# A change to a kernel

A Trainium2 kernel in raw Bass for eight cores. Each change is traced through the code before it is run; then its result is given, and at the end why.

## The inputs

From the reference program:

~~~python
D_MODEL = 1024
BATCH = 1
SEQ = 2048
DEPTH = 1
CHUNK = 64
D_MIX = D_MODEL
D_ATTN = D_MIX // 2
D_LRU = D_MIX - D_ATTN
N_ATTN_HEADS = 8
HEAD_DIM = D_ATTN // N_ATTN_HEADS
N_LRU_BLOCKS = 8
LRU_BLOCK = D_LRU // N_LRU_BLOCKS
LRU_CONV_W = 4
LRU_C = 8.0
LEFT_CHUNKS = 8
BAND = (LEFT_CHUNKS + 1) * CHUNK
MAX_REL = 128
N_REL = (CHUNK - 1) + MAX_REL + 1
D_FF = 2816
FFN_CONV_W = 3
D_IN = 3 * D_ATTN + 2 * D_LRU
ALPHA = (2 * DEPTH) ** 0.25
BETA = (8 * DEPTH) ** -0.25
LN_EPS = 1e-5
NEG_INF = -1e30
kernel_name = "hymba_rglru_chunkattn_convffn_deepnorm"
~~~

The reference program's inputs, by name, type and shape, before any split over the cores:

~~~text
x: float32 [1, 2048, 1024]
ln_in_g: float32 [1024]
ln_in_b: float32 [1024]
w_in: float32 [1, 1024, 2560]
b_in: float32 [1, 2560]
rel_bias: float32 [1, 8, 192]
lru_conv_w: float32 [1, 4, 512]
lru_conv_b: float32 [1, 512]
lru_w_a: float32 [1, 8, 64, 64]
lru_b_a: float32 [1, 512]
lru_w_x: float32 [1, 8, 64, 64]
lru_b_x: float32 [1, 512]
lru_lambda: float32 [1, 512]
w_out: float32 [1, 1024, 1024]
b_out: float32 [1, 1024]
ln1_g: float32 [1, 1024]
ln1_b: float32 [1, 1024]
ffn_w_up: float32 [1, 1024, 5632]
ffn_b_up: float32 [1, 5632]
ffn_conv_w: float32 [1, 3, 5632]
ffn_conv_b: float32 [1, 5632]
ffn_w_down: float32 [1, 2816, 1024]
ffn_b_down: float32 [1, 1024]
ln2_g: float32 [1, 1024]
ln2_b: float32 [1, 1024]
~~~

## The kernel

This version passes the check below. Parts that the changes do not touch are left out, as marked.

~~~python
from contextlib import ExitStack
import numpy as np
import concourse.bass as bass
from concourse import mybir
F32 = mybir.dt.float32
F32R = mybir.dt.float32r
ALU = mybir.AluOpType
ACT = mybir.ActivationFunctionType
AX = mybir.AxisListType
P = 128
CORES = 8
T, D = 2048, 1024
KD = D // P
OWN = T // CORES
HALO = 2
Q = OWN + HALO
DA = 512
# ... lines 18 to 20 left out
FF = 2816
NF = FF // P
EPS = 1e-5
# ... lines 24 to 27 left out
CW, FW = 4, 3
# ... lines 29 to 35 left out
PLAIN = 3
UNITS = NBLK * NA
OWN_AT = BLOCKS[-1][1] - Q
# ... lines 39 to 42 left out
COLS = {}
# ... lines 44 to 47 left out
    _at += _n
NCOLS = _at
JOB_XL, JOB_GATES = 0, 4
CHUNKS = [("k", 0), ("k", 1), ("k", 2), ("g", 0), ("g", 1), ("g", 2), ("g", 3), ("q", 0), ("q", 1), ("q", 2),
          ("q", 3), ("k", 3)]
JOB_CHUNK = list(range(5, 17))
JOB_V = [17, 18, 19, 20]
JOB_OUT = 21
JOB_FFN = 29
# ... lines 57 to 63 stand in the diff
for _kind, _c in CHUNKS:
    GROUPS += [(_kind, _c, 0), (_kind, _c, 1)] if _kind == "k" else [(_kind, _c, 0)]
    GROUP_END.append(len(GROUPS))
V_GROUP = len(GROUPS)
GROUPS += [("v", _j, 0) for _j in range(KT)]
SPLIT_GROUPS = [sum(k != "g" for k, _, _ in GROUPS[:g]) for g in range(len(GROUPS) + 1)]
PROJECT = [("gate", 18), ("w", 6), ("chunk", 0), ("group", 0), ("group", 1), ("w", 7), ("gate", 19),
           ("chunk", 1), ("group", 2), ("group", 3), ("w", 8), ("root", 4), ("u", 16), ("u", 17), ("u", 18), ("u", 19),
           ("scan", 16), ("scan", 17), ("scan", 18), ("scan", 19), ("zero", 0),
# ... lines 73 to 89 left out
def attend_at(u):
    h, half = divmod(u - 6, 2)
    return (h, half) if 0 <= h < HEADS else None
# ... lines 93 to 97 left out
R_HT = 0
R_WXL = R_HT + 2 * KD * 896 * 4
R_LRU = R_WXL + 32768
R_Z = R_LRU + 36864
ZP = D + 8
# ... lines 103 to 109 left out
class Places:
# ... lines 111 to 114 left out
    def at(self, offset, name, shape, dt=F32):
        return self.nc.alloc_sbuf_tensor_at(name, [P, *shape], dt, offset=self.base + offset)
    def little(self, name, shape, dt=F32):
        offset = self.small
        self.small += (int(np.prod(shape)) * 4 + 31) // 32 * 32
        return self.at(offset, name, shape, dt)
class Own:
    def __init__(self, eng, sem):
        self.eng, self.sem, self.n = eng, sem, 0
    def did(self, instruction):
        instruction.then_inc(self.sem, 1)
        self.n += 1
    def wait(self):
        self.eng.wait_ge(self.sem, self.n)
def f32(x):
    return x.bitcast(F32)
def three_passes(pe, out, w_hi, w_lo, x_hi, x_lo, start, stop):
    pe.matmul(out, w_hi, x_hi, start=start, stop=False)
    pe.matmul(out, w_hi, x_lo, start=False, stop=False)
    return pe.matmul(out, w_lo, x_hi, start=False, stop=stop)
def program(nc, io, out):
    stack = ExitStack()
    sem = lambda name, n=None: (stack.enter_context(nc.semaphore(name)) if n is None else
                                [stack.enter_context(nc.semaphore(f"{name}{i}")) for i in range(n)])
    m = Places(nc)
    pair = [stack.enter_context(nc.psum_tensor(f"pair{i}", [P, 1024], F32)) for i in range(4)]
    bank = lambda b: pair[b // 2][:, 512 * (b % 2):512 * (b % 2) + 512]
    hT_hi = m.at(R_HT, "hT_hi", [KD, 896], F32R)
    hT_lo = m.at(R_HT + KD * 896 * 4, "hT_lo", [KD, 896], F32R)
    wxl_hi = m.at(R_WXL, "wxl_hi", [KD, DA], F32R)
    wxl_lo = m.at(R_WXL + 16384, "wxl_lo", [KD, DA], F32R)
    decay = m.at(R_LRU, "decay", [NA, 512])
    inflow = m.at(R_LRU + 8192, "inflow", [NA, 512])
    state = m.at(R_LRU + 16384, "state", [NA, 512])
    xc = [m.at(o, f"xc{i}", [512]) for i, o in enumerate((R_LRU + 24576, R_LRU + 26624, R_RING + 12288))]
    xc_hi = m.at(R_LRU + 28672, "xc_hi", [2, 512], F32R)
    xc_lo = m.at(R_LRU + 32768, "xc_lo", [2, 512], F32R)
    z = m.at(R_Z, "z", [7, ZP])
    raw = m.at(R_RAW, "raw", [RAW_SLOTS, D])
# ... lines 154 to 156 left out
    gain0 = m.at(R_ROWS, "gain0", [D])
    shift0 = m.at(R_ROWS + 4096, "shift0", [D])
    xl = m.at(R_XL, "xl", [2, CW - 1 + 512])
    halo = m.at(R_XH, "halo", [D])
    gw_hi = m.at(R_GW, "gw_hi", [NA, 2, P], F32R)
    gw_lo = m.at(R_GW + 4096, "gw_lo", [NA, 2, P], F32R)
    keys2 = m.at(R_WXL, "keys2", [HEADS, KEYS], F32R)
    mask = m.at(R_WXL + HEADS * KEYS * 4, "mask", [KEYS], F32R)
    valid_raw = m.at(R_XL, "valid_raw", [KEYS])
    wv_hi = m.at(R_LRU, "wv_hi", [KD, DA], F32R)
    wv_lo = m.at(R_LRU + 16384, "wv_lo", [KD, DA], F32R)
    q_both = m.at(R_Z + ZP * 4, "q_both", [HEADS, Q], F32R)
    q_rest = m.at(R_Z + ZP * 4 + HEADS * Q * 4, "q_rest", [HEADS, Q], F32R)
    gl = m.at(R_Z + ZP * 4 + 2 * HEADS * Q * 4, "gl", [NA, Q])
    b_out = m.at(R_LRU + 32768, "b_out", [D])
# ... lines 172 to 180 left out
    near_a = m.at(R_LRU + 32768, "near_a", [4, NEAR])
    near_b = m.at(R_GW + 4736, "near_b", [3, NEAR])
    near_c = m.at(R_LRU + 30336, "near_c", [NEAR])
    near_hi = m.at(R_Z + ZP * 4 + 2 * HEADS * Q * 4, "near_hi", [2, NEAR], F32R)
    near_lo = m.at(R_Z + ZP * 4 + 2 * HEADS * Q * 4 + 2 * NEAR * 4, "near_lo", [2, NEAR], F32R)
    near = [near_a[:, h, :] for h in range(4)] + [near_b[:, h, :] for h in range(3)] + [near_c[:, :]]
    PTB = (KT * Q * 4 + 31) // 32 * 32
    pT_hi = [m.at(o, f"probsT_hi{i}", [KT, Q], F32R) for i, o in enumerate((R_LRU, R_HT + 41088))]
    pT_lo = [m.at(o + PTB, f"probsT_lo{i}", [KT, Q], F32R) for i, o in enumerate((R_LRU, R_HT + 41088))]
    probs = m.at(R_LRU + 14464, "probs", [3, WIN])
    y_hi = m.at(R_HT + 24576, "y_hi", [KD, Q], F32R)
    y_lo = m.at(R_HT + 24576 + KD * Q * 4, "y_lo", [KD, Q], F32R)
    wo_at = [R_HT, R_HT + 8192, R_HT + 16384, R_LRU + 22144] + [R_WXL + 8192 * i for i in range(4)]
    wo_hi = [m.at(o, f"wo_hi{k}", [D], F32R) for k, o in enumerate(wo_at)]
    wo_lo = [m.at(o + 4096, f"wo_lo{k}", [D], F32R) for k, o in enumerate(wo_at)]
    gain1 = m.at(R_LRU + 32768, "gain1", [D])
    shift1 = m.at(R_Z + ZP * 4, "shift1", [D])
    h1T_hi = m.at(R_LRU, "h1T_hi", [KD, Q], F32R)
    h1T_lo = m.at(R_LRU + KD * Q * 4, "h1T_lo", [KD, Q], F32R)
    ffn_at = [R_RING + 8192 * s for s in range(3)] + [R_HT + 8192 * s for s in range(7)] + [R_GW]
    ffn_hi = [m.at(o, f"ffn_hi{s}", [D], F32R) for s, o in enumerate(ffn_at)]
    ffn_lo = [m.at(o + 4096, f"ffn_lo{s}", [D], F32R) for s, o in enumerate(ffn_at)]
    b_down = m.at(R_WXL, "b_down", [D])
    gain2 = m.at(R_WXL + 4096, "gain2", [D])
# ... lines 205 to 212 stand in the diff
    cols = m.little("cols", [NCOLS])
    mask_sel = m.little("mask_sel", [3, P], F32R)
    rate = m.little("rate", [4, NA])
    soft = m.little("softplus_tmp", [4, NA])
    tail = m.little("conv_tail", [NA, CW - 1])
    carry = m.little("carry", [NA])
    stats = m.little("stats", [3, 12])
    mean_var = m.little("mean_var", [3, 2])
    z_shift = m.little("z_shift", [3, 1])
    conv0 = m.little("conv_bias", [2, NA])
    xl_bias = m.little("xl_bias", [2, NA])
# ... lines 224 to 229 stand in the diff
        return cols[:, COLS[name] + i:COLS[name] + i + 1]
    def z_slot(t):
        return halo[:, :] if t == HALO_TILE else z[:, SLOT[t], 0:D]
    def x_slot(t):
        return 7 if t == HALO_TILE else SLOT[t]
    def rows(t):
        return HALO if t == HALO_TILE else P
    def rows_of(half):
        return slice(HD * half, HD * half + HD)
    def cols_of(at, name, i):
        return cols[at, COLS[name] + i:COLS[name] + i + 1]
    def halo_at(h):
        return slice(HB * h + HQ - HALO, HB * h + HQ)
    def job_place(j):
# ... lines 244 to 255 left out
        if j < JOB_FFN:
            return wo_hi[j - JOB_OUT][:, :], wo_lo[j - JOB_OUT][:, :]
        s = (j - JOB_FFN) % FFN_SLOTS
        return ffn_hi[s][:, :], ffn_lo[s][:, :]
    consts_in, ident_in, rows_in, b_out_in, near_in, near_a_in, near_c_in, valid_in, out_stored = map(sem, (
        "consts_in", "ident_in", "rows_in", "b_out_in", "near_in", "near_a_in", "near_c_in", "valid_in",
        "out_stored"))
    x_in, raw_in = sem("x_in", 8), sem("raw_in", RAW_SLOTS)
    w_hi_done, w_lo_dve, w_lo_pool = map(sem, ("w_hi_done", "w_lo_dve", "w_lo_pool"))
    (var_ready, rstd_ready, z_coef, z_ready, z1_ready, turned, h_hi_done, h_part_done, h_lo_done, h_plain_done, b0_split, xl_done, xl_in, xl_ready,
     conv_done, xc_hi_done, xc_lo_done, gates_done, gate_act_done, recur_ready, root_done, u_done,
     scan_done) = map(sem, (
        "var_ready", "rstd_ready", "z_coef", "z_ready", "z1_ready", "turned", "h_hi_done", "h_part_done", "h_lo_done",
# ... lines 269 to 277 stand in the diff
        "attended", "out_hi", "out_lo", "y_lru_hi", "y_lru_lo"))
    (mixed, half_mixed, summed, var1, rstd1, h1_ready, h1_turned, h1_hi, h1_lo, up_done, up_in, up_ready, conv1_done,
     gelu_done, product_done, hid_hi_done, hid_lo_done, down_done, carried2, var2, rstd2, y_ready) = map(sem, (
        "mixed", "half_mixed", "summed", "var1", "rstd1", "h1_ready", "h1_turned", "h1_hi", "h1_lo", "up_done",
        "up_in", "up_ready", "conv1_done", "gelu_done", "product_done", "hid_hi_done", "hid_lo_done",
        "down_done", "carried2", "var2", "rstd2", "y_ready"))
    own_act, own_dve, own_pool = map(sem, ("own_act", "own_dve", "own_pool"))
    def weight_scale(j):
        return SCALE if j in JOB_CHUNK and CHUNKS[JOB_CHUNK.index(j)][0] == "q" else 1.0
    def wait_low(eng, j):
        if j in POOL_JOBS:
            eng.wait_ge(w_lo_pool, sum(i in POOL_JOBS for i in range(j + 1)))
        else:
            eng.wait_ge(w_lo_dve, sum(i not in POOL_JOBS for i in range(j + 1)))
    def wait_place(eng, j):
# ... lines 293 to 299 left out
        elif j in JOB_V:
            eng.wait_ge(y_lru_done, NA)
        elif JOB_OUT <= j < JOB_OUT + 4:
            eng.wait_ge(proj_done, len(GROUPS))
        elif JOB_OUT + 4 <= j < JOB_FFN:
            eng.wait_ge(scored, NU)
        elif j >= JOB_FFN:
            f = j - JOB_FFN
# ... lines 308 to 313 left out
    def wait_used(eng, f):
        t, part = divmod(f, 3)
        if part < 2:
            eng.wait_ge(up_done, 2 * t + part + 1)
        else:
            eng.wait_ge(down_done, t + 1)
# ... lines 320 to 365 left out
    def group_out(g):
        kind, c, part = GROUPS[g]
# ... lines 368 to 370 left out
    RES = [z_slot(14), z_slot(15), halo[:, :]]
    with stack, nc.Block() as block:
        @block.sync
        def _(sp):
# ... lines 375 to 418 left out
            sp.wait_ge(carried, 3)
# ... lines 420 to 424 left out
            for j in range(JOB_OUT + 3, JOB_FFN):
# ... lines 426 to 429 left out
            for j in range(JOB_FFN, JOB_FFN + 6):
                load_job(j)
            sp.wait_ge(mixed, 3)
            for dst, name in ((b_down, "ffn_b_down"), (gain2, "ln2_g"), (shift2, "ln2_b")):
                sp.dma_start(dst[:, :], io[name].partition_broadcast(P)).then_inc(rows_in, 16)
            sp.dma_start(ffn_vec[:, :, :], io["ffn_vectors"]).then_inc(rows_in, 16)
            for j in range(JOB_FFN + 6, JOBS):
                load_job(j)
            sp.wait_ge(y_ready, 1)
            sp.dma_start(out[bass.ts(0, P), :], RES[0]).then_inc(out_stored, 16)
            for half in range(2):
                at = bass.ts(half, D // 2)
                sp.wait_ge(y_ready, 2 + half)
                sp.dma_start(out[bass.ts(1, P), at], RES[1][:, at]).then_inc(out_stored, 16)
            sp.wait_ge(out_stored, 48)
        @block.gpsimd
        def _(pool):
            own = Own(pool, own_pool)
# ... lines 448 to 453 stand in the diff
                own.wait()
                return g.tensor_tensor(out=rstd[0:r, i, :], in0=var_eps[0:r, i, :], in1=minus_half[0:r, :],
                                       op=ALU.pow)
            def norm_of(n):
                t = NORM_ORDER[n]
                r, i = rows(t), n % 3
                pool.wait_ge(var_ready, n + 1)
                own.did(root_var(r, i))
                own.wait()
                g.tensor_scalar(z_shift[0:r, i, :], mean_var[0:r, i, 0:1], rstd[0:r, i, :], -1.0,
                                ALU.mult, ALU.mult).then_inc(z_coef, 1)
            def weights_lo(j):
                hi, lo = job_place(j)
                pool.wait_ge(w_hi_done, j + 1)
                g.tensor_tensor(out=lo, in0=raw[:, j % RAW_SLOTS, :], in1=f32(hi), op=ALU.subtract
                                ).then_inc(w_lo_pool, 1)
            def h_low(b, k):
# ... lines 471 to 474 left out
                g.tensor_scalar(hT_lo[:, k, h_cols(b)], h_part[:, i % 2, 0:BLOCKS[b][1]], 1.0,
                                col("b0", k), ALU.mult, ALU.add).then_inc(h_lo_done, 1)
            def xl_head(s):
# ... lines 478 to 482 left out
                if at_start:
                    own.did(g.tensor_scalar(xl[:, slot, 0:CW - 1], tail[:, c, :], col("keep", at_start[0]),
                                            1.0, ALU.mult, ALU.mult))
                else:
                    own.did(g.tensor_copy(xl[:, slot, 0:CW - 1], tail[:, c, :]))
                pool.wait_ge(xl_in, s + 1)
                for o, i in STARTS[b]:
                    if o:
                        before = xl[:, slot, o:o + CW - 1]
                        own.did(g.tensor_scalar(before, before, col("keep", i), 1.0, ALU.mult, ALU.mult))
                own.wait()
                g.tensor_copy(tail[:, c, :], xl[:, slot, n:n + CW - 1]).then_inc(xl_ready, 1)
                pool.wait_ge(xl_ready, s + 1)
            def xc_low(s):
# ... lines 497 to 499 left out
                g.tensor_tensor(out=xc_lo[:, s % 2, 0:n], in0=xc[s % 3][:, 0:n],
                                in1=f32(xc_hi[:, s % 2, 0:n]), op=ALU.subtract).then_inc(xc_lo_done, 1)
# ... lines 502 to 529 left out
            for stage, i in PROJECT:
# ... lines 531 to 534 left out
                if stage == "zero":
# ... lines 536 to 540 left out
                    own.wait()
# ... lines 542 to 546 left out
                    own.wait()
# ... lines 548 to 557 left out
            def tables(heads, loaded, count):
                pool.wait_ge(loaded, count)
                for h in heads:
                    own.did(g.tensor_scalar(near[h], near[h], col("far", h), None, ALU.subtract))
                    own.wait()
                    step = g.memset(near[h][0:CHUNK, NEAR - CHUNK:NEAR], NEG)
                step.then_inc(near_ready, 1)
            pool.wait_ge(near_in, 32)
            g.tensor_scalar(near_halo[0:HQ, :], near_halo[0:HQ, :],
                            cols[0:HQ, COLS["far_halo"]:COLS["far_halo"] + 1], None, ALU.subtract
                            ).then_inc(near_ready, 1)
            tables((4, 5, 6), near_in, 32)
            tables((0, 1, 2, 3), near_a_in, 16)
            def split_near(h):
# ... lines 572 to 575 left out
                if h == 0:
                    pool.wait_ge(near_ready, 3)
                if h == HEADS - 1:
                    pool.wait_ge(near_ready, 4)
                own.did(g.tensor_copy(near_hi[:, h % 2, :], near[h]))
                own.wait()
                g.tensor_tensor(out=near_lo[:, h % 2, :], in0=near[h], in1=f32(near_hi[:, h % 2, :]),
                                op=ALU.subtract).then_inc(near_split, 1)
            def norm_probs(u):
                r = HQ if u == 0 else P
                pool.wait_ge(recip_done, u + 1)
# ... lines 587 to 590 left out
            for u in range(ATT_STEPS + 1):
# ... lines 592 to 601 left out
                if 3 <= u <= 2 * HEADS + 1 and u % 2 == 1:
# ... lines 603 to 607 left out
                    cols_h = slice(HALO * h, HALO * h + HALO)
                    g.tensor_copy(pT_hi[h % 2][:, 0:5, 0:HALO], hp_hi[:, :, cols_h]).then_inc(halo_copied, 1)
                    g.tensor_copy(pT_lo[h % 2][:, 0:5, 0:HALO], hp_lo[:, :, cols_h]).then_inc(halo_copied, 1)
            for i in range(3):
                pool.wait_ge(var1, i + 1)
                root_var(ROWS1[i][0], i).then_inc(rstd1, 1)
            def cut_up(t):
                for part in range(2):
                    pool.wait_ge(up_in, 2 * t + part + 1)
                    edge = up[:, part, t % 2, 0:HALO]
                    g.tensor_scalar(edge, edge, col("keep", CORES - 1), 1.0, ALU.mult, ALU.mult
# ... lines 619 to 627 stand in the diff
            def weights_hi(j):
                hi, _ = job_place(j)
                act.wait_ge(raw_in[j % RAW_SLOTS], 16 * (j // RAW_SLOTS + 1))
                wait_place(act, j)
                nc.scalar.activation(hi, raw[:, j % RAW_SLOTS, :], ACT.Copy, scale=weight_scale(j)
                                     ).then_inc(w_hi_done, 1)
            def h_high(b, k):
                i = KD * b + k
# ... lines 636 to 638 left out
                bias = 0.0 if b < PLAIN else col("b0", k)
                nc.scalar.activation(hT_hi[:, k, h_cols(b)], turn_bank(i)[:, 0:BLOCKS[b][1]], ACT.Identity,
                                     scale=col("g0", k), bias=bias).then_inc(h_hi_done, 1)
            def xl_evacuate(s):
# ... lines 643 to 647 left out
                if s < NA:
                    extra = bank(2 + s % 2)[:, n:n + 1]
                    own.did(nc.scalar.activation(xl_bias[:, 0, c:c + 1], extra, ACT.Identity,
                                                 bias=col("b_in", 3 * NA + c)))
                    own.did(nc.scalar.activation(conv0[:, 0, c:c + 1], extra, ACT.Identity,
                                                 scale=col("taps", NA * (CW - 1) + c), bias=conv0[:, 1, c:c + 1]))
                    own.wait()
                late = int(b >= PLAIN)
                bias = col("b_in", 3 * NA + c) if late else xl_bias[:, 0, c:c + 1]
                nc.scalar.activation(xl[:, s % 2, CW - 1:CW - 1 + n], bank(2 + s % 2)[:, 0:n], ACT.Identity,
                                     bias=bias).then_inc(xl_in, 1)
# ... lines 659 to 661 left out
                nc.scalar.activation(xc[s % 3][:, 0:n], bank(2 + s % 2)[:, 0:n], ACT.Identity,
                                     scale=col("taps", NA * (CW - 1) + c), bias=conv0[:, late, c:c + 1]
                                     ).then_inc(xc_in, 1)
            def gates(s):
# ... lines 666 to 669 left out
                own.did(nc.scalar.activation(r, r, ACT.Tanh, scale=0.5, bias=col("b_a", c)))
                nc.scalar.activation(i, i, ACT.Tanh, scale=0.5, bias=col("b_x", c))
                own.wait()
# ... lines 673 to 677 left out
                nc.scalar.activation(decay[:, c, 0:n], r, ACT.Exp, scale=rt(0), bias=rt(0))
                nc.scalar.activation(state[:, c, 0:n], r, ACT.Exp, scale=rt(1), bias=rt(1))
                nc.scalar.activation(r, r, ACT.Tanh, scale=rt(2), bias=rt(2)).then_inc(gate_act_done, 1)
            def root(b):
# ... lines 682 to 684 left out
                for i in range(b0 // OWN, (b0 + n - 1) // OWN + 1):
                    at = slice(max(OWN * i - b0, 0), min(OWN * i + OWN - b0, n))
                    step = nc.scalar.activation(state[:, :, at], state[:, :, at], ACT.Sqrt, scale=col("alive", i))
                step.then_inc(root_done, 1)
            def normalise(n):
# ... lines 690 to 693 left out
                nc.scalar.activation(a, a, ACT.Identity, scale=rstd[0:r, i, :], bias=z_shift[0:r, i, :]
# ... lines 695 to 700 left out
            nc.scalar.activation(soft[:, 1, :], soft[:, 0, :], ACT.Exp, scale=-1.0).then_inc(soft_act, 1)
# ... lines 702 to 727 left out
            def project_high(gr):
                kind, c, part = GROUPS[gr]
# ... lines 730 to 736 left out
                if kind == "q":
                    for half in range(2):
                        at, h = rows_of(half), 2 * c + half
                        step = nc.scalar.activation(q_both[at, h, :], src[at, :], ACT.Identity,
                                                    bias=cols_of(at, "b_in", c))
                if kind == "g":
                    step = nc.scalar.activation(gl[:, c, :], src, ACT.Gelu_apprx_tanh,
                                                bias=col("b_in", 4 * NA + c))
# ... lines 745 to 747 left out
            for stage, i in PROJECT:
# ... lines 749 to 752 left out
                if stage == "y_lru":
                    act.wait_ge(valid_in, 16)
                    act.wait_ge(mask_done, 1)
                    nc.scalar.activation(mask[0:1, :], valid_raw[0:1, :], ACT.Copy).then_inc(valid_done, 1)
# ... lines 757 to 762 left out
            act.wait_ge(y_lru_done, NA)
            act.wait_ge(proj_done, len(GROUPS))
            nc.scalar.activation(y_hi[:, NA:KD, :], gl[:, :, :], ACT.Copy).then_inc(y_lru_hi, 1)
            def exponent(u):
# ... lines 767 to 770 left out
                nc.scalar.activation(probs[0:r, u % 3, :], pair[u % 2][0:r, S0:S0 + WIN], ACT.Exp,
                                     bias=neg_max[0:r, u % 3, :], accum_out=total[0:r, u % 3, :]
                                     ).then_inc(exp_done, 1)
            def split_high(u):
                act.wait_ge(probs_turned, u + 1)
                if u == 0:
                    nc.scalar.activation(hp_hi[:, :, :], pair[2][:, 0:5 * HQ].rearrange("p (j q) -> p j q", j=5),
# ... lines 778 to 782 left out
                nc.scalar.activation(pT_hi[h % 2][:, 1 + i:6 + i, HALO + P * i:HALO + P * (i + 1)],
                                     pair[2][:, 0:WIN].rearrange("p (j q) -> p j q", j=5), ACT.Copy
                                     ).then_inc(split_hi, 1)
            for u in range(ATT_STEPS + 1):
# ... lines 787 to 790 left out
                if (h := out_at(u)) is not None:
                    rows_h = slice(HD * (h % 2), HD * (h % 2) + HD)
                    act.wait_ge(attended, h + 1)
                    nc.scalar.activation(y_hi[rows_h, h // 2, :], bank(6 + h % 2)[rows_h, 0:Q], ACT.Identity,
                                         bias=cols[rows_h, COLS["b_in"] + 2 * NA + h // 2:
# ... lines 796 to 798 left out
            for f in range(3):
                weights_hi(JOB_FFN + f)
            for i, (r, c0, _) in enumerate(ROWS1):
                act.wait_ge(h1_turned, i + 1)
                nc.scalar.activation(h1T_hi[:, :, c0:c0 + r],
                                     pair[3][:, 0:KD * r].rearrange("p (k t) -> p k t", k=KD), ACT.Copy
                                     ).then_inc(h1_hi, 1)
            for f in range(3, 6):
                weights_hi(JOB_FFN + f)
            def hidden_high(t):
                act.wait_ge(product_done, t + 1)
                if t >= HID:
                    act.wait_ge(down_done, t - HID + 1)
                nc.scalar.activation(hid_hi[:, t % HID, :], conv[:, 1, t % 2, :], ACT.Copy
                                     ).then_inc(hid_hi_done, 1)
            act.wait_ge(rows_in, 128)
            for t in range(NF):
                for part in range(2):
                    act.wait_ge(up_done, 2 * t + part + 1)
                    if t >= 2:
                        act.wait_ge(conv1_done, 2 * (t - 2) + part + 1)
                    nc.scalar.activation(up[:, part, t % 2, :], bank((2 * t + part) % 4)[:, 0:Q], ACT.Identity,
                                         bias=ffn_vec[:, FW + 1, t + part * NF:t + part * NF + 1]
                                         ).then_inc(up_in, 1)
                    if t + 2 < NF:
                        weights_hi(JOB_FFN + 3 * (t + 2) + part)
                act.wait_ge(conv1_done, 2 * t + 2)
                gate = conv[:, 1, t % 2, :]
                nc.scalar.activation(gate, gate, ACT.Gelu_apprx_tanh).then_inc(gelu_done, 1)
# ... lines 828 to 833 stand in the diff
            v = nc.vector
            def weights_lo(j):
                hi, lo = job_place(j)
                if j in POOL_JOBS:
                    return
                dve.wait_ge(w_hi_done, j + 1)
                src = raw[:, j % RAW_SLOTS, :]
                if weight_scale(j) == 1.0:
                    step = v.tensor_tensor(out=lo, in0=src, in1=f32(hi), op=ALU.subtract)
                else:
                    step = v.scalar_tensor_tensor(lo, src, weight_scale(j), f32(hi), ALU.mult, ALU.subtract)
                step.then_inc(w_lo_dve, 1)
            def mean_and_var(src, r, i, ready):
                own.did(v.bn_stats(stats[0:r, i, 0:6], src[:, 0:D // 2]))
                own.did(v.bn_stats(stats[0:r, i, 6:12], src[:, D // 2:D]))
                own.wait()
                v.bn_aggr(mean_var[0:r, i, :], stats[0:r, i, :]).then_inc(ready, 1)
            def layer_norm(a, r, i, gain, shift, ready, n, done):
                dve.wait_ge(ready[0], n)
                own.did(v.scalar_tensor_tensor(a, a, mean_var[0:r, i, 0:1], gain[0:r, :], ALU.subtract, ALU.mult))
                own.wait()
                dve.wait_ge(ready[1], n)
                v.scalar_tensor_tensor(a, a, rstd[0:r, i, :], shift[0:r, :], ALU.mult, ALU.add
                                       ).then_inc(done, 1)
            def stats_of(n):
# ... lines 859 to 864 left out
                mean_and_var(z_slot(t)[0:rows(t), :], rows(t), n % 3, var_ready)
            def h_partial(b, k):
# ... lines 867 to 869 left out
                if b < PLAIN:
                    v.scalar_tensor_tensor(hT_lo[:, k, h_cols(b)], turn_bank(i)[:, 0:n], col("g0", k),
                                           f32(hT_hi[:, k, h_cols(b)]), ALU.mult, ALU.subtract
# ... lines 873 to 876 left out
                v.scalar_tensor_tensor(h_part[:, i % 2, 0:n], turn_bank(i)[:, 0:n], col("g0", k),
                                       f32(hT_hi[:, k, h_cols(b)]), ALU.mult, ALU.subtract
                                       ).then_inc(h_part_done, 1)
            def convolve(s):
# ... lines 881 to 883 left out
                dve.wait_ge(xc_in, s + 1)
                dve.wait_ge(xl_ready, s + 1)
                for k in range(CW - 1):
                    if k:
                        own.wait()
                    step = v.scalar_tensor_tensor(dst, xl[:, s % 2, k:k + n], col("taps", NA * k + c), dst,
                                                  ALU.mult, ALU.add)
                    if k < CW - 2:
                        own.did(step)
# ... lines 893 to 897 left out
            def gated(s):
# ... lines 899 to 905 left out
                v.scalar_tensor_tensor(state[:, c, 0:n], state[:, c, 0:n], 1.0, bank(4 + s % 2)[:, 0:n],
                                       ALU.add, ALU.mult).then_inc(recur_ready, 1)
            def scan(s):
# ... lines 909 to 916 left out
                if b < NBLK - 1:
                    own.did(step)
                    own.wait()
                    step = v.tensor_copy(carry[:, c:c + 1], state[:, c, n - 1:n])
                step.then_inc(scan_done, 1)
            def chain(instruction):
                own.did(instruction)
                own.wait()
            def biases():
# ... lines 926 to 932 left out
                half = cols[:, COLS["b_a"]:COLS["b_x"] + NA]
                v.tensor_scalar(half, half, 0.5, None, ALU.mult).then_inc(rates_ready, 1)
# ... lines 935 to 957 left out
            v.scalar_tensor_tensor(soft[:, 0, :], lam, -1.0, lam, ALU.mult, ALU.max).then_inc(soft_act, 1)
# ... lines 959 to 969 left out
            v.tensor_scalar(z1, z1, rstd[:, 1, :], z_shift[:, 1, :], ALU.mult, ALU.add).then_inc(z1_ready, 1)
# ... lines 971 to 996 left out
            def project_low(gr):
                kind, c, part = GROUPS[gr]
# ... lines 999 to 1021 left out
            for stage, i in PROJECT:
# ... lines 1023 to 1035 left out
                if stage == "res" and i:
# ... lines 1037 to 1040 left out
                    own.wait()
                    dve.wait_ge(res_row, 1)
                    v.tensor_tensor(out=a, in0=a, in1=b_out[0:r, :], op=ALU.add).then_inc(carried, 1)
                if stage == "y_lru":
                    dve.wait_ge(proj_hi, GROUP_END[LAST_G])
                    dve.wait_ge(scan_done, UNITS)
                    for c in range(NA):
                        v.tensor_tensor(out=gl[:, c, :], in0=gl[:, c, :],
                                        in1=state[:, c, OWN_AT:OWN_AT + Q], op=ALU.mult).then_inc(y_lru_done, 1)
# ... lines 1050 to 1056 left out
            def maximum(u):
# ... lines 1058 to 1060 left out
                if u == 0:
                    dve.wait_ge(near_ready, 1)
                    own.did(v.tensor_tensor(out=sc[:, WIN - NEAR:WIN], in0=sc[:, WIN - NEAR:WIN],
                                            in1=near_halo[0:HQ, :], op=ALU.add))
                    own.wait()
                v.tensor_reduce(neg_max[0:r, u % 3, :], sc, AX.X, ALU.max, negate=True
                                ).then_inc(max_done, 1)
            def invert_total(u):
                r = HQ if u == 0 else P
                dve.wait_ge(exp_done, u + 1)
                v.reciprocal(inv_total[0:r, u % 3, :], total[0:r, u % 3, :]).then_inc(recip_done, 1)
            def split_low(u):
# ... lines 1073 to 1080 left out
                v.tensor_tensor(out=dst, in0=pair[2][:, 0:n].rearrange("p (j q) -> p j q", j=5), in1=f32(hi),
                                op=ALU.subtract).then_inc(split_lo, 1)
# ... lines 1083 to 1101 left out
            for f in range(3):
                weights_lo(JOB_FFN + f)
            dve.wait_ge(rows_in, 64)
            dve.wait_ge(carried, 3)
            def turn_low(i):
                r, c0, _ = ROWS1[i]
                dve.wait_ge(h1_hi, i + 1)
                v.tensor_tensor(out=h1T_lo[:, :, c0:c0 + r],
                                in0=pair[3][:, 0:KD * r].rearrange("p (k t) -> p k t", k=KD),
                                in1=f32(h1T_hi[:, :, c0:c0 + r]), op=ALU.subtract).then_inc(h1_lo, 1)
            for i, (r, _, n) in enumerate(ROWS1):
                res = RES[i][0:r, :]
                if i < 2:
                    dve.wait_ge(mixed, i + 1)
                    v.tensor_tensor(out=res, in0=res, in1=pair[n][0:r, :], op=ALU.add).then_inc(summed, 1)
                    dve.wait_ge(summed, i + 1)
                    mean_and_var(res, r, i, var1)
                else:
                    for half, ready in enumerate(((half_mixed, 1), (mixed, 3))):
                        at = bass.ts(half, D // 2)
                        if half:
                            turn_low(1)
                        dve.wait_ge(*ready)
                        v.tensor_tensor(out=res[:, at], in0=res[:, at], in1=pair[n][0:r, at], op=ALU.add
                                        ).then_inc(summed, 1)
                        dve.wait_ge(summed, 3 + half)
                        own.did(v.bn_stats(stats[0:r, i, 6 * half:6 * half + 6], res[:, at]))
                    own.wait()
                    v.bn_aggr(mean_var[0:r, i, :], stats[0:r, i, :]).then_inc(var1, 1)
# ... lines 1131 to 1134 left out
            for f in range(3, 6):
                weights_lo(JOB_FFN + f)
            def convolve_up(t, part):
                vec = lambda row: ffn_vec[:, row, t + part * NF:t + part * NF + 1]
                src, dst = up[:, part, t % 2, :], conv[:, part, t % 2, :]
                dve.wait_ge(up_ready, 2 * t + part + 1)
                if part and t >= 2:
                    dve.wait_ge(hid_hi_done, t - 1)
                own.did(v.tensor_scalar(dst, src[:, 0:OWN], vec(0), vec(FW), ALU.mult, ALU.add))
                own.wait()
                own.did(v.scalar_tensor_tensor(dst, src[:, 1:1 + OWN], vec(1), dst, ALU.mult, ALU.add))
                own.wait()
                v.scalar_tensor_tensor(dst, src[:, 2:2 + OWN], vec(2), dst, ALU.mult, ALU.add
                                       ).then_inc(conv1_done, 1)
            dve.wait_ge(rows_in, 128)
            for t in range(NF):
                for part in range(2):
                    convolve_up(t, part)
                    if t + 2 < NF:
                        weights_lo(JOB_FFN + 3 * (t + 2) + part)
# ... lines 1155 to 1158 left out
                if t == 1:
                    dve.wait_ge(h1_ready, 3)
                    for i in range(2):
                        v.scalar_tensor_tensor(RES[i], RES[i], ALPHA, b_down[:, :], ALU.mult, ALU.add
                                               ).then_inc(carried2, 1)
                dve.wait_ge(hid_hi_done, t + 1)
                v.tensor_tensor(out=hid_lo[:, t % HID, :], in0=gate, in1=f32(hid_hi[:, t % HID, :]), op=ALU.subtract
                                ).then_inc(hid_lo_done, 1)
# ... lines 1167 to 1195 stand in the diff
            def turn(b, k):
                i = KD * b + k
                wait_norm(pe, TILE_OF_BLOCK[b][-1])
                if i >= 6:
                    before = i - 6 if i < KD else i - 2
                    wait_turn_read(pe, before)
                for n, t in enumerate(TILE_OF_BLOCK[b]):
                    last = nc.tensor.transpose(turn_bank(i)[:, bass.ts(n, P)], z_slot(t)[:, bass.ts(k, P)],
                                               ident[:, :])
                last.then_inc(turned, 1)
            def xl_product(s):
                b, c = divmod(s, NA)
                n = BLOCKS[b][1] + (HALO if b == 0 else 0)
                at = slice(BLOCKS[b][2], BLOCKS[b][2] + n)
                if s >= 2:
                    pe.wait_ge(xc_in, s - 1)
                if s == 0:
                    pe.wait_ge(b0_split, 2)
                for k in range(KD):
# ... lines 1215 to 1218 left out
                    last = three_passes(nc.tensor, bank(2 + s % 2)[:, 0:n], wxl_hi[:, k, bass.ts(c, P)],
                                        wxl_lo[:, k, bass.ts(c, P)], hT_hi[:, k, at],
                                        hT_lo[:, k, at], k == 0, k == KD - 1)
                last.then_inc(xl_done, 1)
            def gates(s):
# ... lines 1224 to 1230 left out
                for kind in range(2):
                    last = three_passes(nc.tensor, bank(4 + 2 * kind + s % 2)[:, 0:n], gw_hi[:, c, kind, :],
                                        gw_lo[:, c, kind, :], xc_hi[:, s % 2, 0:n], xc_lo[:, s % 2, 0:n],
                                        True, True)
                last.then_inc(gates_done, 1)
            for n, t in enumerate(TILE_OF_BLOCK[0]):
                wait_norm(pe, n)
                for k in range(6):
                    last = nc.tensor.transpose(turn_bank(k)[:, bass.ts(n, P)], z_slot(t)[:, bass.ts(k, P)],
                                               ident[:, :])
                    if n == N0 - 1:
                        last.then_inc(turned, 1)
# ... lines 1243 to 1256 left out
            def bank_free(gr):
                if gr < 2:
                    pe.wait_ge(h_part_done, (NBLK - PLAIN) * KD)
                elif gr < 4:
                    pe.wait_ge(xc_in, UNITS)
# ... lines 1262 to 1265 left out
            for stage, i in PROJECT:
                if stage == "gate":
                    gates(i)
                if stage == "chunk":
                    wait_low(pe, JOB_CHUNK[i])
                    for gr in range(GROUP_END[i - 1] if i else 0, GROUP_END[i]):
                        kind, _, part = GROUPS[gr]
                        tokens = KEY_PARTS[part][0] if kind == "k" else OWN_COLS
                        bank_free(gr)
                        for k in range(KD):
                            last = three_passes(nc.tensor, group_out(gr), ring_hi[i % 2][:, k, :],
                                                ring_lo[i % 2][:, k, :], hT_hi[:, k, tokens],
                                                hT_lo[:, k, tokens], k == 0, k == KD - 1)
                        last.then_inc(proj_done, 1)
                if stage == "value":
# ... lines 1281 to 1283 left out
                    for k in range(KD):
                        if i == 0 and k % 2 == 0:
                            wait_low(pe, JOB_V[k // 2])
                        last = three_passes(nc.tensor, group_out(gr), hT_hi[:, k, c0:c0 + P],
                                            hT_lo[:, k, c0:c0 + P], wv_hi[:, k, :], wv_lo[:, k, :],
                                            k == 0, k == KD - 1)
                    last.then_inc(proj_done, 1)
            def scores(u):
# ... lines 1292 to 1308 left out
                if u:
                    pe.wait_ge(near_split, h + 1)
# ... lines 1311 to 1313 left out
                for n, (q, h) in enumerate(terms):
                    for lo, hi in SPLIT:
                        keys = slice(w * P + lo, w * P + hi)
                        last = nc.tensor.matmul(sc[:, lo:hi], q, keys2[:, h, keys], start=False,
                                                stop=n == len(terms) - 1)
                last.then_inc(scored, 1)
            def turn_probs(u):
# ... lines 1321 to 1324 left out
                for j in range(5):
                    last = nc.tensor.transpose(pair[2][:, j * r:(j + 1) * r], probs[0:r, u % 3, bass.ts(j, P)],
                                               ident[0:r, 0:r])
                last.then_inc(probs_turned, 1)
            def attend(h, part):
# ... lines 1330 to 1333 left out
                seen = [(2, 0, Q), (3, 0, Q), (4, 0, Q), (1, 0, HALO + P), (0, 0, HALO), (5, HALO, Q),
                        (6, HALO + P, Q)]
                for n, (j, lo, hi) in list(enumerate(seen))[3 * part:3 + 4 * part]:
                    vs = (v_hi[:, j, bass.ts(h // 2, P)], v_lo[:, j, bass.ts(h // 2, P)])
                    last = three_passes(nc.tensor, bank(6 + h % 2)[:, lo:hi], *vs, pT_hi[h % 2][:, j, lo:hi],
                                        pT_lo[h % 2][:, j, lo:hi], n == 0, n == KT - 1)
                if part:
                    last.then_inc(attended, 1)
            pe.wait_ge(proj_lo, SPLIT_GROUPS[-2])
            pe.wait_ge(valid_done, 1)
            pe.wait_ge(q_halo_done, 2)
            for u in range(ATT_STEPS + 1):
                if u < NU:
                    scores(u)
                if (now := attend_at(u)) is not None:
# ... lines 1349 to 1351 left out
            def mix(i, halves=(0, 1)):
# ... lines 1353 to 1356 left out
                for k in OUT_ORDER:
# ... lines 1358 to 1362 left out
                    for x, w, first in ((y[0], wo_hi[k], k == OUT_ORDER[0]), (y[0], wo_lo[k], False),
                                        (y[1], wo_hi[k], False)):
                        for half in halves:
                            at = bass.ts(half, 512)
                            last = nc.tensor.matmul(pair[n][:, at], x, w[:, at], start=first,
                                                    stop=k == OUT_ORDER[-1] and x is y[1])
                last.then_inc(half_mixed if halves == (0,) else mixed, 1)
            def turn_h1(i):
# ... lines 1371 to 1374 left out
                for k in range(KD):
                    last = nc.tensor.transpose(pair[3][:, k * r:(k + 1) * r], RES[i][0:r, bass.ts(k, P)],
                                               ident[0:r, 0:r])
                last.then_inc(h1_turned, 1)
# ... lines 1379 to 1385 left out
            def up_product(t, part):
                f = 3 * t + part
                w_hi, w_lo = (a[f % FFN_SLOTS][:, :].rearrange("p (k n) -> p k n", k=KD)
                              for a in (ffn_hi, ffn_lo))
                n = 2 * t + part
                wait_low(pe, JOB_FFN + f)
                if n >= 4:
                    pe.wait_ge(up_in, n - 3)
                else:
                    pe.wait_ge(summed, 2)
                for k in range(KD):
# ... lines 1397 to 1426 stand in the diff
    f = lambda x: np.ascontiguousarray(x, dtype=np.float32)
    by_tile = lambda x: x.reshape(-1, P).T
    w_in, w_up = flat["w_in"], flat["ffn_w_up"]
    chunk = lambda w, c0: w[:, c0:c0 + P].reshape(KD, P, P).transpose(1, 0, 2).reshape(P, D)
    wide = lambda w, c0: [w[2 * P * j:2 * P * (j + 1), c0:c0 + DA].reshape(2, P, DA).transpose(1, 0, 2)
                          .reshape(P, D) for j in range(4)]
    gates = np.zeros((P, NA, 2, P), np.float32)
    for g, name in enumerate(("lru_w_a", "lru_w_x")):
        for n, w in enumerate(flat[name]):
            s = slice(HD * (n % 2), HD * (n % 2) + HD)
            gates[s, n // 2, g, s] = w
    first = {"k": DA, "g": 4 * DA, "q": 0}
    jobs = wide(w_in, 3 * DA) + [gates.reshape(P, D)]
    projections = dict(zip(JOB_CHUNK, [chunk(w_in, first[kind] + P * c) for kind, c in CHUNKS]))
# ... lines 1441 to 1443 left out
    for t in range(NF):
# ... lines 1445 to 1454 left out
    at = lambda dist: np.clip(dist, -(CHUNK - 1), MAX_REL) + CHUNK - 1
# ... lines 1456 to 1462 left out
    x = a["x"].reshape(T, D)
    cores = []
    for c in range(CORES):
        start = T - OWN * (c + 1)
        own = dict(shared)
        xs = np.zeros((T, D), np.float32)
        xs[start:] = x[:T - start]
        own["x"], own["x_halo"] = xs, f(xs[T - Q:T - OWN])
        keep = np.ones((P, CORES), np.float32)
        keep[:, start // OWN] = 0.0
        parts = [by_tile(a["ln_in_g"]), by_tile(a["ln_in_b"]), by_tile(flat["b_in"])]
        parts += [by_tile(flat["lru_conv_w"][k]) for k in range(CW)]
        parts += [by_tile(flat[n]) for n in ("lru_conv_b", "lru_b_a", "lru_b_x", "lru_lambda")]
        alive = np.zeros((P, CORES), np.float32)
        alive[:, start // OWN:] = 0.25
        parts += [keep, alive, np.broadcast_to(far, (P, HEADS)), far_halo]
        own["cols"] = f(np.concatenate(parts, axis=1))
# ... lines 1480 to 1482 left out
def kernel(**inputs):
# ... lines 1484 to 1489 left out
    out = nc.dram_tensor("out", [OWN, D], F32, kind="ExternalOutput").ap()
# ... lines 1491 to 1493 left out
~~~

## The check

Each version is built for the chip and then run in the instruction-level simulator with its race detector on. The run must end, and the outputs must be finite and agree with the reference within bounds. A version can fail by a data race, a semaphore race, a deadlock, NaN or inf, wrong values, a read of memory that it has not written, or a refusal by the build. The simulator fills memory that was never written with NaN and refuses most reads of bytes that still belong to an earlier tile.

## Change 1, to the kernel above

~~~diff
--- before.py
+++ after.py
@@ -57,7 +57,8 @@
 JOBS = JOB_FFN + 3 * NF
 RAW_SLOTS = 3
 FFN_SLOTS = 11
-HID = 3
+HID = 5
+KEEP = 5
 POOL_JOBS = {JOB_V[1], JOB_V[3], JOB_OUT + 5, JOB_OUT + 7}
 GROUPS = []
 GROUP_END = []
@@ -205,8 +206,8 @@
     shift2 = m.at(R_WXL + 8192, "shift2", [D])
     up = m.at(R_WXL + 12288, "up", [2, 2, Q])
     conv = m.at(R_WXL + 16448, "conv", [2, 2, OWN])
-    hid_hi = m.at(R_WXL + 20544, "hidden_hi", [HID, OWN], F32R)
-    hid_lo = m.at(R_WXL + 23616, "hidden_lo", [HID, OWN], F32R)
+    hid_hi = m.at(R_LRU + 2 * KD * Q * 4, "hidden_hi", [HID, OWN], F32R)
+    hid_lo = m.at(R_LRU + 2 * KD * Q * 4 + HID * OWN * 4, "hidden_lo", [HID, OWN], F32R)
     ffn_vec = m.at(R_WXL + 26688, "ffn_vectors", [FW + 2, 2 * NF])
     ident = m.little("ident", [P])
     ident_r = m.little("ident_r", [P], F32R)
@@ -224,6 +225,7 @@
     var_eps = m.little("var_eps", [3, 1])
     rstd = m.little("rstd", [3, 1])
     minus_half = m.little("minus_half", [1])
+    eps = m.little("eps", [1])
     neg_max, total, inv_total = (m.little(n, [3, 1]) for n in ("neg_max", "total", "inv_total"))
     assert m.base + m.small <= nc.sbuf_usable_end, (m.base + m.small, nc.sbuf_usable_end)
     def col(name, i=0):
@@ -269,9 +271,9 @@
         "h_plain_done", "b0_split", "xl_done", "xl_in", "xl_ready", "conv_done", "xc_hi_done", "xc_lo_done", "gates_done",
         "gate_act_done", "recur_ready", "root_done", "u_done", "scan_done"))
     (pool_const, soft_act, rates_ready, proj_done, proj_hi, proj_lo, mask_done, q_halo_done, res_row, carried, y_lru_done,
-     valid_done, near_ready, near_split, xc_in, recip_done, down_tile) = map(sem, (
+     valid_done, near_ready, near_split, xc_in, recip_done, down_half) = map(sem, (
         "pool_const", "soft_act", "rates_ready", "proj_done", "proj_hi", "proj_lo", "mask_done", "q_halo_done", "res_row",
-        "carried", "y_lru_done", "valid_done", "near_ready", "near_split", "xc_in", "recip_done", "down_tile"))
+        "carried", "y_lru_done", "valid_done", "near_ready", "near_split", "xc_in", "recip_done", "down_half"))
     (scored, max_done, exp_done, normed, probs_turned, split_hi, split_lo, halo_copied, attended, out_hi,
      out_lo, y_lru_hi, y_lru_lo) = map(sem, (
         "scored", "max_done", "exp_done", "normed", "probs_turned", "split_hi", "split_lo", "halo_copied",
@@ -448,6 +450,7 @@
             g = nc.gpsimd
             g.memset(minus_half[:, :], -0.5).then_inc(pool_const, 1)
             g.memset(tail[:, :, :], 0.0).then_inc(pool_const, 1)
+            g.memset(eps[:, :], EPS).then_inc(pool_const, 1)
             pool.wait_ge(pool_const, 2)
             def root_var(r, i):
                 own.did(g.tensor_scalar(var_eps[0:r, i, :], mean_var[0:r, i, 1:2], EPS, None, ALU.add))
@@ -619,9 +622,6 @@
                                     ).then_inc(up_ready, 1)
             for t in range(NF):
                 cut_up(t)
-            for i in range(2):
-                pool.wait_ge(var2, i + 1)
-                root_var(P, i).then_inc(rstd2, 1)
         @block.scalar
         def _(act):
             own = Own(act, own_act)
@@ -828,6 +828,12 @@
                 if t + 2 < NF:
                     weights_hi(JOB_FFN + 3 * (t + 2) + 2)
                 hidden_high(t)
+            act.wait_ge(pool_const, 3)
+            nc.scalar.activation(soft[:, 0, 0:1], eps[:, :], ACT.Sqrt)
+            for i in range(2):
+                act.wait_ge(var2, i + 1)
+                nc.scalar.activation(var_eps[:, i, :], mean_var[:, i, 1:2], ACT.Sqrt, bias=eps[:, :]
+                                     ).then_inc(rstd2, 1)
         @block.vector
         def _(dve):
             own = Own(dve, own_dve)
@@ -1167,29 +1173,43 @@
                 if t + 2 < NF:
                     weights_lo(JOB_FFN + 3 * (t + 2) + 2)
             dve.wait_ge(carried2, 2)
-            def add_down(i):
-                dve.wait_ge(down_tile, i + 1)
-                own.did(v.tensor_tensor(out=RES[i], in0=RES[i], in1=pair[2 + i][:, :], op=ALU.add))
+            H = D // 2
+            half_of = lambda half: bass.ts(half, D // 2)
+            def add_down(i, half):
+                at = half_of(half)
+                dve.wait_ge(down_half, 2 * i + half + 1)
+                own.did(v.tensor_tensor(out=RES[i][:, at], in0=RES[i][:, at], in1=pair[2 + i][:, at], op=ALU.add))
                 own.wait()
-            def centre(i):
+                own.did(v.bn_stats(stats[:, i, 6 * half:6 * half + 6], RES[i][:, at]))
+            def aggregate(i):
+                own.wait()
+                v.bn_aggr(mean_var[:, i, :], stats[:, i, :]).then_inc(var2, 1)
                 dve.wait_ge(var2, i + 1)
-                own.did(v.scalar_tensor_tensor(RES[i], RES[i], mean_var[:, i, 0:1], gain2[:, :], ALU.subtract,
-                                               ALU.mult))
+            def centre(i, at):
+                own.did(v.scalar_tensor_tensor(RES[i][:, at], RES[i][:, at], mean_var[:, i, 0:1], gain2[:, at],
+                                               ALU.subtract, ALU.mult))
+            def invert_root(i):
+                dve.wait_ge(rstd2, i + 1)
+                own.did(v.reciprocal(rstd[:, i, :], var_eps[:, i, :]))
+            def scale(i, at):
                 own.wait()
-            def scale(i, parts):
-                dve.wait_ge(rstd2, i + 1)
-                for part in range(parts):
-                    at = bass.ts(part, D // parts)
-                    v.scalar_tensor_tensor(RES[i][:, at], RES[i][:, at], rstd[:, i, :], shift2[:, at], ALU.mult,
-                                           ALU.add).then_inc(y_ready, 1)
-            add_down(0)
-            mean_and_var(RES[0], P, 0, var2)
-            centre(0)
-            add_down(1)
-            scale(0, 1)
-            mean_and_var(RES[1], P, 1, var2)
-            centre(1)
-            scale(1, 2)
+                v.scalar_tensor_tensor(RES[i][:, at], RES[i][:, at], rstd[:, i, :], shift2[:, at], ALU.mult,
+                                       ALU.add).then_inc(y_ready, 1)
+            whole = slice(0, D)
+            add_down(0, 0)
+            add_down(0, 1)
+            aggregate(0)
+            centre(0, whole)
+            invert_root(0)
+            scale(0, whole)
+            add_down(1, 0)
+            add_down(1, 1)
+            aggregate(1)
+            centre(1, half_of(0))
+            invert_root(1)
+            scale(1, half_of(0))
+            centre(1, half_of(1))
+            scale(1, half_of(1))
         @block.tensor
         def _(pe):
             pe.wait_ge(ident_in, 16)
@@ -1397,30 +1417,39 @@
                     last = three_passes(nc.tensor, bank(n % 4)[:, 0:Q], w_hi[:, k, :], w_lo[:, k, :],
                                         h1T_hi[:, k, :], h1T_lo[:, k, :], k == 0, k == KD - 1)
                 last.then_inc(up_done, 1)
-            def down_product(t):
+            def down_ready(t):
+                wait_low(pe, JOB_FFN + 3 * t + 2)
+                pe.wait_ge(hid_lo_done, t + 1)
+            def down_half_product(t, i, half):
                 f = 3 * t + 2
                 w_hi, w_lo = ffn_hi[f % FFN_SLOTS], ffn_lo[f % FFN_SLOTS]
-                wait_low(pe, JOB_FFN + f)
-                pe.wait_ge(hid_lo_done, t + 1)
+                g_hi, g_lo = hid_hi[:, t % HID, bass.ts(i, P)], hid_lo[:, t % HID, bass.ts(i, P)]
+                at = bass.ts(half, 512)
+                return three_passes(nc.tensor, pair[2 + i][:, at], g_hi, g_lo, w_hi[:, at], w_lo[:, at],
+                                    t == 0, t == NF - 1)
+            def down_product(t):
+                down_ready(t)
                 for i in range(2):
-                    g = (hid_hi[:, t % HID, bass.ts(i, P)], hid_lo[:, t % HID, bass.ts(i, P)])
-                    for x, w, first in ((g[0], w_hi, t == 0), (g[0], w_lo, False), (g[1], w_hi, False)):
-                        for half in range(2):
-                            at = bass.ts(half, 512)
-                            last = nc.tensor.matmul(pair[2 + i][:, at], x, w[:, at], start=first,
-                                                    stop=t == NF - 1 and x is g[1])
-                    if t == NF - 1:
-                        last.then_inc(down_tile, 1)
-                if t < NF - 1:
-                    last.then_inc(down_done, 1)
+                    for half in range(2):
+                        last = down_half_product(t, i, half)
+                last.then_inc(down_done, 1)
             pe.wait_ge(h1_lo, 3)
             for t in range(NF):
                 up_product(t, 0)
                 up_product(t, 1)
-                if t >= HID - 1:
-                    down_product(t - HID + 1)
-            for t in range(NF - HID + 1, NF):
-                down_product(t)
+                if 2 <= t < NF - KEEP + 2:
+                    down_product(t - 2)
+            kept = range(NF - KEEP, NF)
+            for t in kept:
+                down_ready(t)
+                for half in range(2):
+                    last = down_half_product(t, 0, half)
+                    if t == NF - 1:
+                        last.then_inc(down_half, 1)
+            for half in range(2):
+                for t in kept:
+                    last = down_half_product(t, 1, half)
+                last.then_inc(down_half, 1)
 def host_layout(inputs):
     a = {k: np.asarray(v) for k, v in inputs.items()}
     flat = {k: v[0] for k, v in a.items() if not k.startswith("ln_in")}
~~~

### Trace

1. Hunks in order.
- Constants: `HID` goes from 3 to 5, and `KEEP = 5` is new.
- `hid_hi`/`hid_lo` move from R_WXL to R_LRU + 2·KD·Q·4, with five slots each.
- `eps` is a new little tile.
- Semaphore `down_tile` becomes `down_half`.
- Pool adds a third `pool_const` memset and loses its two `root_var ... rstd2` calls.
- Act gains a warm-up Sqrt into `soft[:, 0, 0:1]` and two Sqrt activations into `var_eps`, which increment `rstd2`.
- DVE's tail is rewritten by halves, with a reciprocal into `rstd`.
- PE's `down_product` is split into halves (banks of pair[2] and pair[3]). The loop runs it for `2 <= t < NF - KEEP + 2`, and tiles `range(NF - KEEP, NF)` are finished afterwards with no `down_done`.

2. The moved hidden buffers. Q = 256 + 2 = 258, so 2·8·258·4 = 16512. `hid_hi` spans 16512..21632 and `hid_lo` spans 21632..26752, both relative to R_LRU.
- `h1T_hi`/`h1T_lo` end at exactly 16512, so they do not overlap.
- `gain1` starts at 32768, which is clear.
- `probs` (from 14464) and `wo_hi[3]`/`wo_lo[3]` (22144..30336) do overlap.

Can a mix still be reading wo[3] when DVE writes `hid_lo`, after Act's `hid_hi`? `hidden_high(0)` waits `product_done` 1. That chain goes back through `up_done` 1 to PE's `up_product`, issued after the mixes, and the skill page on the tensor engine states that matmuls complete in program order. DVE also waits `mixed` 3 before the FFN. The overlap is ordered. Lines 172 to 180 are left out, so other names in that region cannot be listed.

3. `eps`. It is 32 bytes more of the little area, guarded by the assert on `nc.sbuf_usable_end`. The total cannot be formed because the offsets at lines 97 to 109 are left out. The growth is small.

4. Pool constants. Three memsets now come before `pool.wait_ge(pool_const, 2)`. Does 2 still mean the first two? All three increments come from one engine's queue in program order, and the engine queue is stated to be strict FIFO. `minus_half` and `tail` are therefore the first two. Act waits 3 for `eps`, which is the total of the printed increments.

5. Removed block. Pool's `rstd2` increments are replaced by Act's two, and the DVE waits on `rstd2` want 1 and 2, so the counts agree. `var_eps` row i is written by Act after `var2`, and DVE reads it after `rstd2`. `eps[:, :]` is a [P,1] bias, which is legal on ScalarE. The warm-up Sqrt writes `soft`, last used early on.

6. DVE tail. `down_half` increments: i=0 half 0, i=0 half 1, i=1 half 0, i=1 half 1. The waits want 1, 2, 3, 4, which matches. `aggregate` begins with `own.wait()`, covering both `bn_stats`. `centre` follows the `var2` wait. `scale` begins with `own.wait()`, covering `centre` and `invert_root`. `y_ready` counts 1, 2, 3, as the store loop wants.

7. PE accumulation. `three_passes(..., t == 0, t == NF - 1)` sets start only on the first matmul for each bank. Each half is its own 2 KiB bank, so one half's start does not clear the other. In the kept part, tile 0 sums t = 17..21 on both halves, then tile 1 sums them by half. The sums are complete.

8. Who waits on `down_done`, and how high does it go? NF = 2816/128 = 22. `down_product(t - 2)` runs for t = 2..18, so for tiles 0..16, and each gives one increment. The total is 17. Before the change, tiles 0..20 incremented, for a total of 21. The kept tiles are 17..21, and the lines for those increment only `down_half`.

9. First waiter: `hidden_high`, with `if t >= HID: act.wait_ge(down_done, t - HID + 1)`. At t = 5 it wants 1. At t = 12 it wants 8. At t = 21 it wants 17, which is exactly the total. The hidden slots hold tiles 17..21 in slots 2, 3, 4, 0, 1. This waiter is satisfied.

10. Second waiter: the weight slots. `wait_used(eng, f)` has `t, part = divmod(f, 3)` and, for part 2, `eng.wait_ge(down_done, t + 1)`. Slots come from `s = (j - JOB_FFN) % FFN_SLOTS` with FFN_SLOTS still 11. Job f therefore overwrites the slot of job f - 11. Lines 308 to 313, where the call stands, are left out, but a helper taking an earlier job can only guard that reuse: with f itself, job f would wait for its own consumption and never load.

Some of the down jobs (part 2) that get displaced:
- f = 13 replaces job 2 (tile 0) and wants `down_done` 1.
- f = 37 replaces job 26 = 3·8 + 2 and wants 9.
- f = 61 replaces job 50 = 3·16 + 2 and wants 17, which is reached.
- f = 64 replaces job 53 = 3·17 + 2 (slot 9 for both) and wants 18.

Job 64 is up weight tile 21, part 1, and it exists, since the last job is 65. Tile 17 is the first kept tile, so the 18th increment does not exist.

11. Following it. Act reaches `weights_hi(JOB_FFN + 3 * (t + 2) + part)` for f = 64 at t = 19, part 1. In `wait_place` it waits for `down_done` 18 with the count at 17 at most. DVE's `weights_lo` for that job waits `w_hi_done`, and PE stops by `up_product(21, 1)` at `wait_low(pe, JOB_FFN + 64)`. Act, stuck at t = 19, also never writes the gelu of tile 19. The kept products come after the up loop on PE, so tile 17's down product cannot run either. Even if it ran, it would not raise `down_done`. Nothing breaks the circle.

12. If the hidden wait did not cover this reuse, slot 9 would be overwritten by job 64 before PE reads tile 17's down weights for the kept products. That would be a race or wrong values. But the passing kernel needs that guard, and `wait_used` names it.

13. Weighing. The hidden buffers (steps 2 and 9), the accumulation and the tail hold. KEEP = 5 fits the five hidden slots but not the eleven weight slots: job 64 needs `down_done` 18 against 17 increments. That holds on every schedule and comes before the tail. The forecast is a hang in the FFN loop near t = 19, with a race as the lesser alternative.

Verdict before the run: it deadlocks (chance of passing: 4 in 100).

### Result

The version deadlocked.

~~~text
DeadlockException: Deadlock detected!
simulate(): machine quiescent with 18 timeline(s) still parked — deadlock:
  core 0 I-1013: parked on SemWait { wait: SyncWait { sync_type: semaphore, id: 186, ant_name: Some("up_in"), wait_mode: sem_ge_imm, wait_value: Some(41), wait_reg: None }, receive_overhead_ns: 35 }
  core 0 I-2123: parked on SemWait { wait: SyncWait { sync_type: semaphore, id: 193, ant_name: Some("down_done"), wait_mode: sem_ge_imm, wait_value: Some(18), wait_reg: None }, receive_overhead_ns: 8 }
  core 0 I-3540: parked on SemWait { wait: SyncWait { sync_type: semaphore, id: 120, ant_name: Some("w_hi_done"), wait_mode: sem_ge_imm, wait_value: Some(94), wait_reg: None }, receive_overhead_ns: 7 }
[cut]
~~~

## Trying a fix

Steps 10 and 11 found this: `down_done` 18 is the wait for job 64's slot; `w_hi_done` 94 is that job, 29 + 64 + 1; `up_in` 41 is `cut_up(20)`. `KEEP = 5` set it off. Tile 17 must finish inside the loop, so four tiles may be kept.

~~~diff
--- before.py
+++ after.py
@@ -59,5 +59,5 @@
 FFN_SLOTS = 11
 HID = 5
-KEEP = 5
+KEEP = 4
 POOL_JOBS = {JOB_V[1], JOB_V[3], JOB_OUT + 5, JOB_OUT + 7}
 GROUPS = []
~~~

The loop now covers tiles 0 to 17, so `down_done` reaches 18. `down_product(17)` follows `up_product(19, 1)` and needs nothing that Act produces after its wait for job 64. Kept jobs 56, 59, 62 and 65 would be displaced first by job 67, which does not exist. The last hidden wait still wants 17. No space changes. The remaining risk is a race in the moved buffers or the new tail that the deadlock hid. Chance of passing: 90 in 100.

The patched version passed the check.

The run confirms that letting tile 17 through the loop removes the deadlock, and that no second fault in the moved buffers or the new tail stops the check; the patched version was not run on a chip. The patch cures the fault. It gives up one kept tile of five and leaves all five hidden slots in place. The message prints the parked wait for `down_done` 18. That this wait is the call in the left-out lines 308 to 313, made for job 64, is inferred, and the passing run agrees with it. The other hunks passed together and none was tested alone.

## Why change 1 failed

The rule is in the code: a wait must not exceed the increments that can precede it. Before the change, every tile but the last raised `down_done`, 21 in all, and the product of each tile whose down weight slot is loaded again (tiles 0 to 17) came inside the loop, where it did not depend on the load that waits for it. A chip would hang too: the Trainium skill's page "Debugging Trainium Hangs" lists unsatisfiable semaphore waits as a cause.

The trace in hindsight. The forecast was right; steps 8, 10 and 11 decided it and hold. The message prints no count, but a parked wait fits the total of step 8. Two slips do not touch the verdict. Step 3 says that lines 97 to 109 are left out, but the offsets from `R_HT` to `ZP` in that range are printed, and only line 97 and lines 103 to 109 are missing there. Step 2 says that other names in the region cannot be listed, but the printed `state`, `wv_lo`, `xc[0]` and `xc[1]` also overlap the moved hidden buffers. Step 10 rested on the left-out call of `wait_used` and inferred its argument as the job 11 earlier. The parked value bears that out, and with it the guard that step 12 assumed. Steps 2 and 3 left other buffers near `R_LRU` and the space total open. The patched version passed with the move of the hidden buffers, `eps`, the Sqrt and the half-wise tail still in place, with five hidden slots and four kept tiles.

To carry over. When a change holds back loop iterations that used to increment a semaphore, recount the total and compare it with the largest value each waiter asks for, including waiters on a different ring (here eleven weight slots beside five hidden slots). Check also that each increment a waiter needs can happen before that wait is passed: had the kept products raised `down_done` after the loop, the total would have sufficed and the circle of step 11 would have remained.
